# A change to a kernel

A Trainium2 kernel in Tile for eight cores. Each change is traced through the code before it is run; then its result is given, and at the end why.

## The inputs

From the reference program:

~~~python
D_MODEL = 1024
BATCH = 1
SEQ = 512
DEPTH = 1
N_Q_HEADS = 16
N_KV_HEADS = 4
HEAD_DIM = 64
WINDOW = 128
ATTN_BLOCK = WINDOW
SSD_EXPAND = 2
D_INNER = SSD_EXPAND * D_MODEL
SSD_HEAD_DIM = 64
N_SSD_HEADS = D_INNER // SSD_HEAD_DIM
N_SSD_GROUPS = 4
D_STATE = 128
SSD_CONV = 4
CHUNK = 128
D_FF = 2816
FFN_CONV = 3
EPS = 1e-5
NEG = -1e30
Q_DIM = N_Q_HEADS * HEAD_DIM
KV_DIM = N_KV_HEADS * HEAD_DIM
BC_DIM = N_SSD_GROUPS * D_STATE
XBC_DIM = D_INNER + 2 * BC_DIM
IN_SPLITS = (Q_DIM, KV_DIM, KV_DIM, D_INNER, XBC_DIM, N_SSD_HEADS, D_MODEL, D_MODEL)
IN_DIM = sum(IN_SPLITS)
kernel_name = "hybrid_swa_sink_ssd_convffn"
_drawn_inputs = setup_float32
def setup_float32(seed: int = 0) -> dict:
    key = jax.random.key(0)
    ks = jax.random.split(key, 24)
    f32 = jnp.float32
    nrm = lambda k, shape, scale: jax.random.normal(k, shape, f32) * scale
    dt0 = jnp.exp(jax.random.uniform(ks[9], (DEPTH, N_SSD_HEADS), f32,
                                     jnp.log(0.001), jnp.log(0.1)))
    return {
        "x": nrm(ks[0], (BATCH, SEQ, D_MODEL), 1.0),
        "norm1_w": 1.0 + nrm(ks[1], (DEPTH, D_MODEL), 0.02),
        "w_in": nrm(ks[2], (DEPTH, D_MODEL, IN_DIM), D_MODEL ** -0.5),
        "b_gate": nrm(ks[3], (DEPTH, 2 * D_MODEL), 0.02),
        "attn_sinks": nrm(ks[4], (DEPTH, N_Q_HEADS), 0.5),
        "w_attn_o": nrm(ks[5], (DEPTH, Q_DIM, D_MODEL), Q_DIM ** -0.5),
        "ssd_conv_w": nrm(ks[6], (DEPTH, SSD_CONV, XBC_DIM), SSD_CONV ** -0.5),
        "ssd_conv_b": nrm(ks[7], (DEPTH, XBC_DIM), 0.02),
        "dt_bias": dt0 + jnp.log(-jnp.expm1(-dt0)),
        "a_log": jnp.log(jax.random.uniform(ks[10], (DEPTH, N_SSD_HEADS), f32, 1.0, 16.0)),
        "d_skip": 1.0 + nrm(ks[11], (DEPTH, N_SSD_HEADS), 0.02),
        "ssd_norm_w": 1.0 + nrm(ks[12], (DEPTH, D_INNER), 0.02),
        "w_ssd_o": nrm(ks[13], (DEPTH, D_INNER, D_MODEL), D_INNER ** -0.5),
        "w_out": nrm(ks[14], (DEPTH, D_MODEL, D_MODEL), D_MODEL ** -0.5),
        "norm2_w": 1.0 + nrm(ks[15], (DEPTH, D_MODEL), 0.02),
        "w_up": nrm(ks[16], (DEPTH, D_MODEL, 2 * D_FF), D_MODEL ** -0.5),
        "ffn_conv_w": nrm(ks[17], (DEPTH, FFN_CONV, 2 * D_FF), FFN_CONV ** -0.5),
        "ffn_conv_b": nrm(ks[18], (DEPTH, 2 * D_FF), 0.02),
        "w_down": nrm(ks[19], (DEPTH, D_FF, D_MODEL), D_FF ** -0.5),
        "final_norm_w": 1.0 + nrm(ks[20], (D_MODEL,), 0.02),
    }
def setup_float32(seed=0):
    import zlib
    import numpy as np
    out = dict(_drawn_inputs(seed))
    spreads = {}
    factors = {'norm1_w': 3.161,
     'b_gate': 8.0,
     'attn_sinks': 28.496,
     'ssd_conv_b': 3.838,
     'd_skip': 62.704,
     'ssd_norm_w': 5.556,
     'norm2_w': 4.27,
     'ffn_conv_b': 4.311,
     'final_norm_w': 8.709}
    for name, (base, spread) in spreads.items():
        noise = np.random.default_rng([zlib.crc32(name.encode()), seed]).standard_normal(out[name].shape)
        drawn = base * np.exp(spread * noise) if base else spread * noise
        out[name] = __import__('jax').numpy.asarray(drawn.astype(out[name].dtype))
    for name, factor in factors.items():
        out[name] = (out[name] * factor).astype(out[name].dtype)
    return out
def setup_inputs():
    return {k: jnp.asarray(v).astype(jnp.bfloat16) for k, v in setup_float32(0).items()}
~~~

## The kernel

This version passes the check below.

~~~python
import numpy as np
import ml_dtypes
import concourse.bass as bass
from concourse import mybir
F32 = mybir.dt.float32
BF = mybir.dt.bfloat16
I32 = mybir.dt.int32
AF = mybir.ActivationFunctionType
ALU = mybir.AluOpType
AX = mybir.AxisListType
S = 512
D = 1024
EPS = 1e-5
NEG = -1e30
QOFF, KOFF, VOFF, ZOFF, XOFF = 0, 1024, 1280, 1536, 3584
BOFF, COFF, DTOFF, GAOFF, GSOFF = 5632, 6144, 6656, 6688, 7712
DFF = 2816
FT = ((0, 128), (128, 128), (256, 96))
NP = 2
PW = S // NP
CPP = PW // 128
def input_shard_spec():
    return {}
CA, CB, CS = 768, 788, 794
TABW = 802
def _table():
    i = np.arange(128)
    t = np.zeros((8, 128, TABW), np.float64)
    t[:, :, 0:128] = np.eye(128)
    t[:, :, 128:256] = i[:, None] <= i[None, :]
    t[:, :, 256:384] = i[:, None] > i[None, :]
    t[:, :, 384:512] = 1.0
    t[:, :, 512:640] = np.where(i[None, :] > i[:, None], 0.0, NEG)
    t[:, :, 640:768] = np.where(i[None, :] <= i[:, None], 0.0, NEG)
    for c in range(8):
        tiles = [2 * c, 2 * c + 1, 16 + c // 2, 20 + c // 2]
        for u, tl in enumerate(tiles):
            for tap in range(4):
                t[c, tap * 24 + tl, CA + 4 * u + tap] = 1.0
            t[c, 96 + tl, CA + 16 + u] = 1.0
        t[c, c, CB] = 0.5
        t[c, 8 + c, CB + 1] = 0.5
        t[c, 16 + 2 * c, CB + 2] = 1.0
        t[c, 17 + 2 * c, CB + 3] = 1.0
        t[c, 32 + c, CB + 4] = 0.5
        for r in range(8):
            t[c, :, CS + r] = 1.0 if r // 2 == c // 2 else 0.0
    return t.astype(ml_dtypes.bfloat16)
def kernel(tc, ins, outs):
    nc = tc.nc
    pid = nc.partition_id()
    kv = pid // 2
    G = [list(range(8))]
    tab_d = nc.inline_tensor(_table(), name="own_tab")
    from contextlib import ExitStack
    with ExitStack() as es:
        sb = es.enter_context(tc.sbuf_pool(name="sb", bufs=1))
        wk = es.enter_context(tc.sbuf_pool(name="wk", bufs=2))
        ps = es.enter_context(tc.psum_pool(name="ps", bufs=3))
        es.enter_context(tc.manual_schedule())
        _n = [0]
        def T(shape, dt=BF, name=None):
            _n[0] += 1
            return sb.tile(shape, dt, name=name or f"t{_n[0]}")
        def W(shape, dt, tag, bufs=2):
            _n[0] += 1
            return wk.tile(shape, dt, name=f"w{_n[0]}", tag=tag, bufs=bufs)
        def P(tag="A"):
            _n[0] += 1
            return ps.tile([128, 512], F32, name=f"p{_n[0]}", tag=tag, bufs={"A": 3, "B": 3, "C": 2}[tag])
        w_in = ins["w_in"][0].rearrange("(k p) c -> p k c", p=128)
        x_sb = T([128, 4, 1024], name="x_sb")
        x_r = ins["x"][0].rearrange("(a p) c -> p a c", p=128)
        cst = T([128, TABW], name="cst")
        ident, low, up, ones = (cst[:, 128 * i:128 * (i + 1)] for i in range(4))
        msk = cst[:, 512:768]
        sel = cst[:, CS:CS + 8]
        wq = T([128, 8, 128], name="wq")
        wkk = T([128, 8, 2, 64], name="wkk")
        wvdt = T([128, 8, 68], name="wvdt")
        wxs = T([128, 8, 256], name="wxs")
        wB = T([128, 8, 128], name="wB")
        wC = T([128, 8, 128], name="wC")
        wz = T([128, 8, 256], name="wz")
        wg = T([128, 8, 2, 128], name="wg")
        xo_sb = T([128, 4, 128], name="xo_sb")
        wao = T([128, 8, 128], name="wao")
        wso = T([128, 16, 128], name="wso")
        wout = T([128, 8, 128], name="wout")
        wu = T([128, 8, 2, 352], name="wu")
        wu_r = ins["w_up"][0].rearrange("(k p) c -> p k c", p=128)
        wd = [T([m, 8, 128], name=f"wd{i}") for i, (o, m) in enumerate(FT)]
        wd_r = ins["w_down"][0].rearrange("(r q) c -> q r c", q=352)
        my = bass.ds(pid * 128, 128)
        def ld(dst, src):
            nc.sync.dma_start(out=dst, in_=src)
        def ldv(dst, src):
            nc.gpsimd.dma_start(out=dst, in_=src)
        vecN = T([8, 128], name="vecN")
        vecA = T([120, 128], name="vecA")
        vecB = T([40, 128], name="vecB")
        vecF = T([8, 352], name="vecF")
        row = T([128, 16], name="row")
        fwb = T([128, 128], name="fwb")
        ld(x_sb[:, 0, :], x_r[:, 0, :])
        ld(x_sb[:, 1, :], x_r[:, 1, :])
        ld(cst[:], tab_d[bass.ds(pid, 1), :, :].rearrange("o p r -> (o p) r"))
        ld(x_sb[:, 2, :], x_r[:, 2, :])
        ld(x_sb[:, 3, :], x_r[:, 3, :])
        ldv(vecN[:], ins["norm1_w"][0].rearrange("(k p) -> k p", p=128))
        ldv(vecA[0:96, :], ins["ssd_conv_w"][0].rearrange("t (k p) -> (t k) p", p=128))
        ldv(vecA[96:120, :], ins["ssd_conv_b"][0].rearrange("(k p) -> k p", p=128))
        ld(row[:, 0:4], ins["dt_bias"][:, bass.ds(pid * 4, 4)].broadcast_to([128, 4]))
        ld(row[:, 4:8], ins["a_log"][:, bass.ds(pid * 4, 4)].broadcast_to([128, 4]))
        ld(row[:, 8:12], ins["d_skip"][:, bass.ds(pid * 4, 4)].broadcast_to([128, 4]))
        ld(row[:, 12:14], ins["attn_sinks"][:, bass.ds(pid * 2, 2)].broadcast_to([128, 2]))
        ld(wvdt[:, :, 0:64], w_in[:, :, bass.ds(kv * 64 + VOFF, 64)])
        ld(wvdt[:, :, 64:68], w_in[:, :, bass.ds(pid * 4 + DTOFF, 4)])
        ld(wq[:], w_in[:, :, my])
        ld(wkk[:, :, 0, :], w_in[:, :, bass.ds(kv * 64 + KOFF, 64)])
        ld(wB[:], w_in[:, :, bass.ds(kv * 128 + BOFF, 128)])
        ld(wC[:], w_in[:, :, bass.ds(kv * 128 + COFF, 128)])
        ld(wxs[:], w_in[:, :, bass.ds(pid * 256 + XOFF, 256)])
        ld(wz[:], w_in[:, :, bass.ds(pid * 256 + ZOFF, 256)])
        ld(wg[:, :, 0, :], w_in[:, :, bass.ds(pid * 128 + GAOFF, 128)])
        ld(wg[:, :, 1, :], w_in[:, :, bass.ds(pid * 128 + GSOFF, 128)])
        ld(wao[:], ins["w_attn_o"][0].rearrange("(k p) c -> p k c", p=128)[:, :, my])
        ld(xo_sb[:], x_r[:, :, my])
        ld(wso[:], ins["w_ssd_o"][0].rearrange("(k p) c -> p k c", p=128)[:, :, my])
        ld(wout[:], ins["w_out"][0].rearrange("(k p) c -> p k c", p=128)[:, :, my])
        ld(wu[:, :, 0, :], wu_r[:, :, bass.ds(pid * 352, 352)])
        ld(wu[:, :, 1, :], wu_r[:, :, bass.ds(pid * 352 + DFF, 352)])
        for i, (o, m) in enumerate(FT):
            ld(wd[i][:], wd_r[o:o + m, :, my])
        ldv(vecF[0:6, :], ins["ffn_conv_w"][0].rearrange("t (v c) -> (t v) c", v=2)[:, bass.ds(pid * 352, 352)])
        ldv(vecF[6:8, :], ins["ffn_conv_b"].rearrange("o (v c) -> (o v) c", v=2)[:, bass.ds(pid * 352, 352)])
        ldv(vecB[0:16, :], ins["b_gate"][0].rearrange("(k p) -> k p", p=128))
        ldv(vecB[16:32, :], ins["ssd_norm_w"][0].rearrange("(k p) -> k p", p=128))
        ldv(vecB[32:40, :], ins["norm2_w"][0].rearrange("(k p) -> k p", p=128))
        ldv(fwb[:], ins["final_norm_w"][my].unsqueeze(0).broadcast_to([128, 128]))
        xnT = T([128, 8, 512], name="xnT")
        v_sb = T([128, 4, 64], name="v_sb")
        qT = T([128, 2, 512], name="qT")
        kT = T([128, 512], name="kT")
        attnT = T([128, 512], name="attnT")
        dec = T([128, 4, 4, 128], name="dec")
        Eb = T([128, 4, 4, 128], name="Eb")
        diag = T([128, 4, 4, 128], name="diag")
        dgD = T([128, 2, 128], name="dgD")
        cbuf = T([128, 4, 515], name="cbuf")
        cout = T([128, 4, 512], name="cout")
        zs = T([128, 2, 512], name="zs")
        tg = T([128, 2, 512], name="tg")
        xoT = T([128, 512], F32, name="xoT")
        xow = T([128, 512], F32, name="xow")
        n1w = T([128, 8], F32, name="n1w")
        v1 = T([128, 20], F32, name="v1")
        v1b = T([128, 5], F32, name="v1b")
        v2 = T([128, 24], F32, name="v2")
        fdg = T([128, 6, 3, 128], name="fdg")
        hT = T([128, 512], F32, name="hT")
        hTb = T([128, 512], BF, name="hTb")
        ubuf = T([128, 6, 514], name="ubuf")
        rb = T([128, 14], F32, name="rb")
        negA = T([128, 4], F32, name="negA")
        dtr = T([128, 4, 4], F32, name="dtr")
        dta = T([128, 4, 4], F32, name="dta")
        dt = T([128, 4, 4], F32, name="dt")
        dA = T([128, 4, 4], F32, name="dA")
        dAb = T([128, 4, 4], BF, name="dAb")
        dcy = T([128, 2, 4, 4], F32, name="dcy")
        ss1 = T([128, 4], F32, name="ss1")
        rs1 = T([128, 4], F32, name="rs1")
        dgx = T([128, 4, 128], name="dgx")
        eps_t = T([128, 1], F32, name="eps_t")
        wz0 = T([128, 512], name="wz0")
        FW = 130
        at_all = [T([128, 8, CPP * FW], name=f"at_all{i}") for i in range(NP)]
        ssq_all = [T([128, 8, CPP], F32, name=f"ssq_all{i}") for i in range(NP)]
        y_all = [T([128, 8, 2, PW], name=f"y_all{i}") for i in range(NP)]
        cm_all = [T([128, 8, PW], name=f"cm_all{i}") for i in range(NP)]
        h_all = [T([128, 8, PW], name=f"h_all{i}") for i in range(NP)]
        hsq_all = [T([128, 8, CPP], F32, name=f"hsq_all{i}") for i in range(NP)]
        g_all = [[y_all[i][:, :, 0, :], y_all[i][:, :, 1, :], cm_all[i][0:96, :, :]] for i in range(NP)]
        shared = [t for i in range(NP) for t in (at_all[i], ssq_all[i], y_all[i], cm_all[i], h_all[i], hsq_all[i])]
        nc.vector.memset(wz0[:], 0.0)
        nc.vector.memset(eps_t[:], EPS)
        nc.scalar.preload_act_table_set("natural_log_exp_and_others")
        nc.gpsimd.memset(qT[:], 0.0)
        nc.gpsimd.memset(cbuf[:, :, 0:3], 0.0)
        nc.gpsimd.memset(ubuf[:, :, 0:2], 0.0)
        cc = es.enter_context(tc.collective(replica_groups=G, shared_outs=[t[:] for t in shared], sems=10 * NP + 2))
        sidx = [0]
        def ag(dst, src, pat="R p f -> S p R f"):
            s = cc.sems[sidx[0]]
            sidx[0] += 1
            inc = cc.remote_dma_broadcast_einops(dst, src, remote_sem=s, repeat=pat)
            cc.wait_inc(s, inc, acquire=[dst])
        pz = P("B")
        for _ in range(14):
            nc.tensor.matmul(pz[:], lhsT=wz0[:, 0:128], rhs=wz0[:], start=True, stop=True)
        def sumsq(a):
            junk = W([128, 1024], BF, "junk")
            if a % 2 == 0:
                nc.scalar.activation(junk[:], x_sb[:, a, :], AF.Square, accum_out=ss1[:, a:a + 1])
            else:
                nc.vector.scalar_tensor_tensor(junk[:], x_sb[:, a, :], 1.0, x_sb[:, a, :], op0=ALU.mult, op1=ALU.mult,
                                               accum_out=ss1[:, a:a + 1])
        def rstd1(e):
            sl = slice(2 * e, 2 * e + 2)
            nc.scalar.activation(rs1[:, sl], ss1[:, sl], AF.Ln, bias=eps_t[:, 0:1], scale=1.0 / D)
            nc.scalar.activation(rs1[:, sl], rs1[:, sl], AF.Exp, scale=-0.5)
            for a in (2 * e, 2 * e + 1):
                nc.vector.tensor_scalar(dgx[:, a, :], ident, rs1[:, a:a + 1], None, op0=ALU.mult)
        def transposes(e, mid=None):
            banks = []
            for kk in range(4):
                p = P("AB"[kk % 2])
                for q in range(2):
                    k = 2 * kk + q
                    for a in range(2):
                        nc.tensor.matmul(p[:, 256 * q + 128 * a:256 * q + 128 * a + 128],
                                         lhsT=x_sb[:, 2 * e + a, 128 * k:128 * k + 128], rhs=dgx[:, 2 * e + a, :],
                                         start=True, stop=True)
                banks.append(p)
            for n, kk in enumerate((0, 2, 1, 3)):
                if n == 2 and mid:
                    mid()
                for q in range(2):
                    k = 2 * kk + q
                    ps_, xs_ = banks[kk][:, 256 * q:256 * q + 256], xnT[:, k, 256 * e:256 * e + 256]
                    if kk < 2:
                        nc.scalar.activation(xs_, ps_, AF.Copy, scale=n1w[:, k:k + 1])
                    else:
                        nc.vector.tensor_scalar(xs_, ps_, n1w[:, k:k + 1], None, op0=ALU.mult)
        def proj(w_ap, i, tag="A"):
            p = P(tag)
            for k in range(8):
                nc.tensor.matmul(p[:, 0:PW], lhsT=w_ap(k), rhs=xnT[:, k, PW * i:PW * i + PW], start=(k == 0), stop=(k == 7))
            return p
        pvd = P("C")
        def vdt(e):
            for a in (2 * e, 2 * e + 1):
                for k in range(8):
                    nc.tensor.matmul(pvd[:, 128 * a:128 * a + 68], lhsT=xnT[:, k, 128 * a:128 * a + 128], rhs=wvdt[:, k, :],
                                     start=(k == 0), stop=(k == 7))
        def vdt2():
            pvd4 = pvd[:].rearrange("p (a c) -> p a c", a=4)
            nc.vector.tensor_tensor(dtr[:], pvd4[:, :, 64:68], rb[:, 0:4].unsqueeze(1).broadcast_to([128, 4, 4]), op=ALU.add)
            nc.vector.tensor_copy(v_sb[:], pvd4[:, :, 0:64])
            nc.scalar.activation(dta[:], dtr[:], AF.Abs)
            nc.scalar.activation(dta[:], dta[:], AF.Exp, scale=-1.0)
            nc.scalar.activation(dta[:], dta[:], AF.Ln, bias=1.0)
        def dts():
            nc.vector.scalar_tensor_tensor(dt[:], dtr[:], 0.0, dta[:], op0=ALU.max, op1=ALU.add)
            nc.vector.tensor_tensor(dA[:], dt[:], negA[:].unsqueeze(1).broadcast_to([128, 4, 4]), op=ALU.mult)
            nc.vector.tensor_copy(dAb[:], dA[:])
        def dcys():
            pds = P("C")
            dAf = dAb[:].rearrange("p c h -> p (c h)")
            nc.tensor.matmul(pds[:, 0:16], lhsT=up, rhs=dAf, start=True, stop=True)
            nc.tensor.matmul(pds[:, 16:32], lhsT=ones, rhs=dAf, start=True, stop=True)
            nc.scalar.activation(dcy[:].rearrange("p a c h -> p (a c h)"), pds[:, 0:32], AF.Exp)
        tris = {}
        def mktri(c, eng):
            tris[c] = W([128, 4, 128], BF, "tri", bufs=4)
            for h in range(4):
                eng.tensor_scalar(tris[c][:, h, :], low, dA[:, c, h:h + 1], None, op0=ALU.mult)
        def decays(c):
            p = P("B")
            nc.tensor.matmul(p[:], lhsT=up, rhs=tris[c][:].rearrange("p h l -> p (h l)"), start=True, stop=True)
            nc.scalar.activation(dec[:, c, :, :].rearrange("p h l -> p (h l)"), p[:], AF.Exp)
            if c > 0:
                pe = P("B")
                nc.tensor.matmul(pe[:], lhsT=ones, rhs=tris[c][:].rearrange("p h l -> p (h l)"), start=True, stop=True)
                nc.scalar.activation(Eb[:, c, :, :].rearrange("p j l -> p (j l)"), pe[:], AF.Exp)
        def qproj(i):
            cs = slice(PW * i, PW * i + PW)
            p = proj(lambda k: wq[:, k, :], i)
            for h in range(2):
                hs = slice(64 * h, 64 * h + 64)
                nc.scalar.activation(qT[hs, h, cs], p[hs, 0:PW], AF.Copy, scale=0.125)
        def kproj(i):
            cs = slice(PW * i, PW * i + PW)
            p = proj(lambda k: wkk[:, k, :, :].rearrange("p a b -> p (a b)"), i)
            nc.scalar.activation(kT[:, cs], p[:, 0:PW], AF.Copy)
        at = {}
        def scores(i):
            B = CPP
            mx = W([128, B, 2], F32, "mx")
            scs = []
            for bl in range(B):
                b = i * B + bl
                kw = 128 if b == 0 else 256
                sc = P("B")
                scv = sc[:, 0:2 * kw].rearrange("p (h k) -> p h k", h=2)
                for h in range(2):
                    nc.tensor.matmul(scv[:, h, :], lhsT=ident, rhs=msk[:, 256 - kw:256], start=True, stop=False)
                    nc.tensor.matmul(scv[:, h, :], lhsT=qT[:, h, 128 * b:128 * b + 128],
                                     rhs=kT[:, 128 * b + 128 - kw:128 * b + 128], start=False, stop=True)
                nc.vector.tensor_reduce(mx[:, bl, :], scv, axis=AX.X, op=ALU.max)
                scs.append(scv)
            ngm = W([128, B, 2], F32, "ngm")
            sink = rb[:, 12:14].unsqueeze(1).broadcast_to([128, B, 2])
            nc.vector.tensor_tensor(ngm[:], mx[:], sink, op=ALU.max)
            nc.vector.tensor_scalar(ngm[:], ngm[:], -1.0, None, op0=ALU.mult)
            sk = W([128, B, 2], F32, "sk")
            nc.vector.tensor_tensor(sk[:], ngm[:], sink, op=ALU.add)
            nc.scalar.activation(sk[:], sk[:], AF.Exp)
            pr = W([128, B, 2, 256], BF, "pr")
            den = W([128, B, 2], F32, "den")
            for bl in range(B):
                kw = 128 if i * B + bl == 0 else 256
                for h in range(2):
                    nc.scalar.activation(pr[:, bl, h, 0:kw], scs[bl][:, h, :], AF.Exp, bias=ngm[:, bl, h:h + 1],
                                         accum_out=den[:, bl, h:h + 1])
            at[i] = (sk, pr, den)
        def probs(i):
            B = CPP
            sk, pr, den = at[i]
            nc.vector.tensor_tensor(den[:], den[:], sk[:], op=ALU.add)
            rden = W([128, B, 2], F32, "rden")
            nc.vector.reciprocal(rden[:], den[:])
            dgs = []
            for bl in range(B):
                dg = W([128, 2, 128], BF, "dg")
                for h in range(2):
                    nc.vector.tensor_scalar(dg[:, h, :], ident, rden[:, bl, h:h + 1], None, op0=ALU.mult)
                dgs.append(dg)
            at[i] = (pr, dgs)
        def pv(i):
            pr, dgs = at[i]
            po = P("C")
            prTs = []
            for bl in range(CPP):
                b = i * CPP + bl
                nk = 1 if b == 0 else 2
                pt = P("B")
                ptv = pt[:, 0:256 * nk].rearrange("p (h t q) -> p h t q", h=2, t=nk)
                for h in range(2):
                    for t in range(nk):
                        nc.tensor.matmul(ptv[:, h, t, :], lhsT=pr[:, bl, h, 128 * t:128 * t + 128], rhs=dgs[bl][:, h, :],
                                         start=True, stop=True)
                prT = W([128, 2, 2, 128], BF, "prT")
                if bl == 0:
                    nc.vector.tensor_copy(prT[:, :, 0:nk, :], ptv)
                else:
                    nc.scalar.activation(prT[:, :, 0:nk, :], ptv, AF.Copy)
                prTs.append(prT)
            return po, prTs
        def pv2(i, po, prTs):
            for bl in range(CPP):
                b = i * CPP + bl
                nk = 1 if b == 0 else 2
                for h in range(2):
                    for t in range(nk):
                        nc.tensor.matmul(po[64 * h:64 * h + 64, 128 * bl:128 * bl + 128], lhsT=v_sb[:, b + 1 - nk + t, :],
                                         rhs=prTs[bl][:, h, t, :], start=(t == 0), stop=(t == nk - 1))
            nc.scalar.activation(attnT[:, PW * i:PW * i + PW], po[:, 0:PW], AF.Copy)
            ag(at_all[i][:, :, 0:PW], attnT[:, PW * i:PW * i + PW])
        pv1 = P("C")
        def tabN():
            nc.tensor.matmul(pv1[:, 0:8], lhsT=vecN[:], rhs=ident[0:8, 0:8], start=True, stop=True)
            nc.vector.tensor_copy(n1w[:], pv1[:, 0:8])
        def tab1():
            nc.tensor.matmul(pv1[:, 8:28], lhsT=vecA[:], rhs=cst[0:120, CA:CA + 20], start=True, stop=True)
            nc.vector.tensor_copy(v1[:], pv1[:, 8:28])
        def tab1b():
            nc.vector.tensor_copy(rb[:], row[:, 0:14])
            expA = W([128, 4], F32, "expA")
            nc.scalar.activation(expA[:], rb[:, 4:8], AF.Exp)
            nc.vector.tensor_scalar(negA[:], expA[:], -1.0, None, op0=ALU.mult)
            nc.vector.tensor_copy(wkk[:, :, 1, :], wkk[:, :, 0, :])
        def mkdiag(t, eng):
            for u in range(4):
                eng.tensor_scalar(diag[:, t, u, :], ident, v1[:, 4 * t + u:4 * t + u + 1], None, op0=ALU.mult)
        def mkD():
            for j in range(2):
                for e in range(2):
                    nc.vector.tensor_scalar(dgD[64 * e:64 * e + 64, j, :], ident[64 * e:64 * e + 64, :],
                                            rb[64 * e:64 * e + 64, 8 + 2 * j + e:9 + 2 * j + e], None, op0=ALU.mult)
        pv2s = []
        def tab2():
            p = P("C")
            for f, (o, m) in enumerate(FT):
                nc.tensor.matmul(p[0:m, 8 * f:8 * f + 8], lhsT=vecF[:, o:o + m], rhs=ident[0:8, 0:8], start=True, stop=True)
            nc.tensor.matmul(p[:, 24:29], lhsT=vecB[:], rhs=cst[0:40, CB:CB + 5], start=True, stop=True)
            pv2s.append(p)
        def tab2b():
            p = pv2s[0]
            for f, (o, m) in enumerate(FT):
                nc.vector.tensor_copy(v2[0:m, 8 * f:8 * f + 8], p[0:m, 8 * f:8 * f + 8])
            nc.vector.tensor_copy(v1b[:], p[:, 24:29])
        def mkfdg():
            for f, (o, m) in enumerate(FT):
                for v in range(2):
                    for u in range(3):
                        cc_ = 8 * f + 2 * u + v
                        nc.gpsimd.tensor_scalar(fdg[0:m, 3 * v + f, u, 0:m], ident[0:m, 0:m], v2[0:m, cc_:cc_ + 1], None, op0=ALU.mult)
        def tabx():
            p = P("C")
            for a in range(4):
                nc.tensor.matmul(p[:, 128 * a:128 * a + 128], lhsT=xo_sb[:, a, :], rhs=ident, start=True, stop=True)
            nc.vector.tensor_copy(xoT[:], p[:])
            nc.vector.tensor_scalar(xow[:], xoT[:], v1b[:, 4:5], 2.0, op0=ALU.mult, op1=ALU.mult)
        wts = [lambda k: wxs[:, k, 0:128], lambda k: wxs[:, k, 128:256], lambda k: wB[:, k, :], lambda k: wC[:, k, :]]
        def cproj(t, i, act=False):
            p = proj(wts[t], i)
            if act:
                nc.scalar.activation(cbuf[:, t, 3 + PW * i:3 + PW * i + PW], p[:, 0:PW], AF.Copy)
            else:
                nc.vector.tensor_copy(cbuf[:, t, 3 + PW * i:3 + PW * i + PW], p[:, 0:PW])
        def conv(t, i):
            pc = P()
            for u in range(4):
                nc.tensor.matmul(pc[:, 0:PW], lhsT=diag[:, t, u, :], rhs=cbuf[:, t, PW * i + u:PW * i + u + PW],
                                 start=(u == 0), stop=(u == 3))
            nc.scalar.activation(cout[:, t, PW * i:PW * i + PW], pc[:, 0:PW], AF.Silu, bias=v1[:, 16 + t:17 + t])
        def zproj(j, i):
            p = proj(lambda k: wz[:, k, 128 * j:128 * j + 128], i)
            nc.scalar.activation(zs[:, j, PW * i:PW * i + PW], p[:, 0:PW], AF.Silu)
        def gate(j, i, tag="A"):
            p = proj(lambda k: wg[:, k, j, :], i, tag)
            nc.scalar.activation(tg[:, j, PW * i:PW * i + PW], p[:, 0:PW], AF.Tanh, scale=0.5, bias=v1b[:, j:j + 1])
        def rsqrt(v, n):
            y = W([128, n], F32, "ny")
            sh = W([128, n], I32, "nsh")
            nc.vector.tensor_scalar(sh[:], v[:].bitcast(I32), 1, None, op0=ALU.arith_shift_right)
            nc.vector.tensor_scalar(y[:].bitcast(I32), sh[:], -1.0, 1597463007.0, op0=ALU.mult, op1=ALU.add)
            for _ in range(2):
                q = W([128, n], F32, "nq")
                nc.vector.scalar_tensor_tensor(q[:], y[:], -0.5, y[:], op0=ALU.mult, op1=ALU.mult)
                nc.vector.tensor_tensor(q[:], q[:], v[:], op=ALU.mult)
                y2 = W([128, n], F32, "ny2")
                nc.vector.scalar_tensor_tensor(y2[:], q[:], 1.5, y[:], op0=ALU.add, op1=ALU.mult)
                y = y2
            return y
        def rbd(rs, n):
            t = W([128, n, 128], BF, f"dgr{n}")
            for c in range(n):
                nc.vector.tensor_scalar(t[:, c, :], ident, rs[:, c:c + 1], None, op0=ALU.mult)
            return t
        def rbm(t, n):
            p = P("C")
            nc.tensor.matmul(p[:, 0:128 * n], lhsT=ones, rhs=t[:].rearrange("p n l -> p (n l)"), start=True, stop=True)
            return p
        def rbcast(rs, n):
            return rbm(rbd(rs, n), n)
        st8 = {}
        prevb, prevf = {}, {}
        def ssdA1(i):
            c0 = i * CPP
            nb = min(CPP, 3 - c0)
            p = P("B")
            for cl in range(CPP):
                cs = slice(128 * (c0 + cl), 128 * (c0 + cl) + 128)
                nc.tensor.matmul(p[:, 128 * cl:128 * cl + 128], lhsT=cout[:, 2, cs], rhs=cout[:, 3, cs], start=True, stop=True)
                if cl < nb:
                    nc.tensor.matmul(p[:, 256 + 128 * cl:384 + 128 * cl], lhsT=cout[:, 2, cs], rhs=ident, start=True, stop=True)
            cbm = W([128, CPP, 128], BF, "cbm")
            nc.vector.tensor_tensor(cbm[:], p[:, 0:256].rearrange("p (c l) -> p c l", c=CPP),
                                    low.unsqueeze(1).broadcast_to([128, CPP, 128]), op=ALU.mult)
            Bs = W([128, CPP, 128], BF, "Bs")
            nc.scalar.activation(Bs[:, 0:nb, :], p[:, 256:256 + 128 * nb].rearrange("p (c l) -> p c l", c=nb), AF.Copy)
            M = W([128, CPP, 4, 128], BF, "M", bufs=1)
            for cl in range(CPP):
                nc.vector.tensor_tensor(M[:, cl, :, :], dec[:, c0 + cl, :, :],
                                        cbm[:, cl, :].unsqueeze(1).broadcast_to([128, 4, 128]), op=ALU.mult)
            st8[i] = [Bs, M]
        def ssdA2(i):
            c0 = i * CPP
            nb = min(CPP, 3 - c0)
            p = P("B")
            for cl in range(CPP):
                for j in range(2):
                    nc.tensor.matmul(p[:, 256 * cl + 128 * j:256 * cl + 128 * j + 128],
                                     lhsT=cout[:, j, 128 * (c0 + cl):128 * (c0 + cl) + 128], rhs=ident, start=True, stop=True)
            xc = W([128, CPP, 4, 64], BF, "xc")
            nc.vector.tensor_tensor(xc[:], p[:].rearrange("p (c h e) -> p c h e", c=CPP, h=4),
                                    dt[:, c0:c0 + CPP, :].unsqueeze(3).broadcast_to([128, CPP, 4, 64]), op=ALU.mult)
            xcd = W([128, CPP, 4, 64], BF, "xcd")
            nc.vector.tensor_tensor(xcd[:, 0:nb], xc[:, 0:nb], dcy[:, 0, c0:c0 + nb, :].unsqueeze(3).broadcast_to([128, nb, 4, 64]),
                                    op=ALU.mult)
            st8[i] += [xc, xcd]
        def ssdB(i):
            py = P("A")
            pyv = py[:].rearrange("p (j l) -> p j l", j=2)
            for j in range(2):
                nc.tensor.matmul(pyv[:, j, :], lhsT=dgD[:, j, :], rhs=cout[:, j, PW * i:PW * i + PW], start=(j == 0), stop=False)
            for cl in range(CPP):
                c = i * CPP + cl
                ls = slice(128 * cl, 128 * cl + 128)
                Bs, M, xc, xcd = (t[:, cl] for t in st8[i])
                if c < 3:
                    pst = P("B")
                    nc.tensor.matmul(pst[:, 0:256], lhsT=Bs, rhs=xcd.rearrange("p h e -> p (h e)"), start=True, stop=True)
                    pn = W([128, 256], F32, "pn")
                    pb = W([128, 256], BF, "pb")
                    if c == 0:
                        nc.vector.tensor_copy(pb[:], pst[:, 0:256])
                        nc.scalar.activation(pn[:], pst[:, 0:256], AF.Copy)
                    else:
                        nc.vector.tensor_tensor(pn[:].rearrange("p (h e) -> p h e", h=4),
                                                prevf[c - 1][:].rearrange("p (h e) -> p h e", h=4),
                                                dcy[:, 1, c, :].unsqueeze(2).broadcast_to([128, 4, 64]), op=ALU.mult)
                        nc.vector.tensor_tensor(pb[:], pn[:], pst[:, 0:256], op=ALU.add)
                        if c < 2:
                            nc.vector.tensor_tensor(pn[:], pn[:], pst[:, 0:256], op=ALU.add)
                    prevf[c], prevb[c] = pn, pb
                for h in range(4):
                    j, e = divmod(h, 2)
                    nc.tensor.matmul(pyv[64 * e:64 * e + 64, j, ls], lhsT=xc[:, h, :], rhs=M[:, h, :],
                                     start=False, stop=False)
            return pyv
        def ssdB2(i, pyv):
            for cl in range(CPP):
                c = i * CPP + cl
                if c == 0:
                    continue
                ls = slice(128 * cl, 128 * cl + 128)
                CE = ces[c]
                for h in range(4):
                    j, e = divmod(h, 2)
                    nc.tensor.matmul(pyv[64 * e:64 * e + 64, j, ls], lhsT=prevb[c - 1][:, 64 * h:64 * h + 64], rhs=CE[:, h, :],
                                     start=False, stop=(cl == CPP - 1 and h >= 2))
        ces = {}
        def mkCE(i):
            for c in range(i * CPP, i * CPP + CPP):
                if c > 0:
                    ces[c] = W([128, 4, 128], BF, "CE")
                    nc.vector.tensor_tensor(ces[c][:], Eb[:, c, :, :],
                                            cout[:, 3, 128 * c:128 * c + 128].unsqueeze(1).broadcast_to([128, 4, 128]), op=ALU.mult)
        def ssdC(i, pyv):
            y = W([128, 2, PW], BF, "y")
            nc.vector.tensor_tensor(y[:], pyv, zs[:, :, PW * i:PW * i + PW], op=ALU.mult)
            sq = W([128, 2, PW], BF, "sq")
            nc.scalar.activation(sq[:], y[:], AF.Square)
            return y, sq
        def ssdD(i, y, sq):
            pss = P("C")
            for cl in range(CPP):
                for j in range(2):
                    nc.tensor.matmul(pss[:, cl:cl + 1], lhsT=sq[:, j, 128 * cl:128 * cl + 128], rhs=ones[:, 0:1],
                                     start=(j == 0), stop=(j == 1))
            ssq = W([128, CPP], F32, "ssq")
            nc.vector.tensor_copy(ssq[:], pss[:, 0:CPP])
            ag(ssq_all[i][:], ssq[:])
        def ssq_in(i, v):
            sm = W([128, CPP, 8], F32, "sm")
            nc.vector.tensor_tensor(sm[:], ssq_all[i][:].rearrange("p r c -> p c r"),
                                    sel.unsqueeze(1).broadcast_to([128, CPP, 8]), op=ALU.mult)
            st = W([128, CPP], F32, "st")
            nc.vector.tensor_reduce(st[:], sm[:], axis=AX.X, op=ALU.add)
            nc.vector.tensor_scalar(v, st[:], 1.0 / 512, EPS, op0=ALU.mult, op1=ALU.add)
        def hsq_in(i, v):
            st = W([128, CPP], F32, "sth")
            nc.vector.tensor_reduce(st[:], hsq_all[i][:].rearrange("p r c -> p c r"), axis=AX.X, op=ALU.add)
            nc.vector.tensor_scalar(v, st[:], 1.0 / D, EPS, op0=ALU.mult, op1=ALU.add)
        def ynorm(i, y, pR):
            yn = W([128, 2, PW], BF, "yn")
            for j in range(2):
                nc.vector.scalar_tensor_tensor(yn[:, j, :], y[:, j, :], v1b[:, 2 + j:3 + j], pR[:, 0:PW], op0=ALU.mult, op1=ALU.mult)
            ag(y_all[i][:], yn[:], "R p j f -> S p R j f")
        c1s = {}
        def mixA(i):
            cs = slice(PW * i, PW * i + PW)
            pa = P("C")
            for k in range(8):
                nc.tensor.matmul(pa[:, 0:PW], lhsT=wao[:, k, :], rhs=at_all[i][:, k, 0:PW], start=(k == 0), stop=(k == 7))
            c1s[i] = W([128, PW], F32, "c1")
            nc.vector.scalar_tensor_tensor(c1s[i][:], tg[:, 0, cs], 1.0, pa[:, 0:PW], op0=ALU.add, op1=ALU.mult)
        def mixB(i, mid=None):
            cs = slice(PW * i, PW * i + PW)
            pss = P("C")
            for k in range(16):
                if k == 10 and mid:
                    mid()
                nc.tensor.matmul(pss[:, 0:PW], lhsT=wso[:, k, :], rhs=y_all[i][:, k // 2, k % 2, :], start=(k == 0), stop=(k == 15))
            c2 = W([128, PW], F32, "c2")
            nc.vector.scalar_tensor_tensor(c2[:], tg[:, 1, cs], 1.0, pss[:, 0:PW], op0=ALU.add, op1=ALU.mult)
            cm = W([128, PW], BF, "cm")
            nc.vector.tensor_tensor(cm[:], c1s[i][:], c2[:], op=ALU.add)
            ag(cm_all[i][:], cm[:])
        def mixC(i):
            cs = slice(PW * i, PW * i + PW)
            pm = P("C")
            for k in range(8):
                nc.tensor.matmul(pm[:, 0:PW], lhsT=wout[:, k, :], rhs=cm_all[i][:, k, :], start=(k == 0), stop=(k == 7))
            hw = W([128, PW], BF, "hw")
            nc.vector.scalar_tensor_tensor(hw[:], pm[:, 0:PW], v1b[:, 4:5], xow[:, cs], op0=ALU.mult, op1=ALU.add)
            ag(h_all[i][:], hw[:])
            nc.vector.scalar_tensor_tensor(hT[:, cs], pm[:, 0:PW], 0.5, xoT[:, cs], op0=ALU.mult, op1=ALU.add)
            sq = W([128, PW], BF, "hsq")
            nc.scalar.activation(sq[:], hT[:, cs], AF.Square)
            hsqs[i] = sq
            nc.vector.tensor_copy(hTb[:, cs], hT[:, cs])
        hsqs = {}
        def mixD(i):
            sq = hsqs[i]
            ph = P("C")
            for cl in range(CPP):
                nc.tensor.matmul(ph[:, cl:cl + 1], lhsT=sq[:, 128 * cl:128 * cl + 128], rhs=ones[:, 0:1], start=True, stop=True)
            hs = W([128, CPP], F32, "hs")
            nc.vector.tensor_copy(hs[:], ph[:, 0:CPP])
            ag(hsq_all[i][:], hs[:])
        Rs = {}
        def ffnR(i, pR):
            Rs[i] = W([128, PW], F32, "R")
            nc.scalar.activation(Rs[i][:], pR, AF.Copy)
        def upm(f, v, i, tag="A"):
            o, m = FT[f]
            p = P(tag)
            for k in range(8):
                nc.tensor.matmul(p[0:m, 0:PW], lhsT=wu[:, k, v, o:o + m], rhs=h_all[i][:, k, :], start=(k == 0), stop=(k == 7))
            return p
        def upe(f, v, i, p):
            o, m = FT[f]
            nc.vector.tensor_tensor(ubuf[0:m, 3 * v + f, 2 + PW * i:2 + PW * i + PW], p[0:m, 0:PW], Rs[i][0:m, :], op=ALU.mult)
        def up_(f, v, i, tag="A"):
            upe(f, v, i, upm(f, v, i, tag))
        def fconv(f, i, send=True):
            o, m = FT[f]
            pc = P("B")
            for v in (1, 0):
                for u in range(3):
                    nc.tensor.matmul(pc[0:m, PW * v:PW * v + PW], lhsT=fdg[0:m, 3 * v + f, u, 0:m],
                                     rhs=ubuf[0:m, 3 * v + f, PW * i + u:PW * i + u + PW], start=(u == 0), stop=(u == 2))
            sg = W([128, PW], BF, "sg")
            nc.scalar.activation(sg[0:m, :], pc[0:m, PW:2 * PW], AF.Silu, bias=v2[0:m, 8 * f + 7:8 * f + 8])
            gg = W([128, PW], BF, "gg", bufs=4)
            nc.vector.scalar_tensor_tensor(gg[0:m, :], pc[0:m, 0:PW], v2[0:m, 8 * f + 6:8 * f + 7], sg[0:m, :],
                                           op0=ALU.add, op1=ALU.mult)
            if send:
                ag(g_all[i][f], gg[0:m, :])
            return gg[0:m, :]
        def down1(c, fs_, p=None):
            i, cl = divmod(c, CPP)
            if p is None:
                p = P("B")
                nc.tensor.matmul(p[:, 0:128], lhsT=hTb[:, 128 * c:128 * c + 128], rhs=ident, start=True, stop=False)
            for f in fs_:
                for r in range(8):
                    nc.tensor.matmul(p[:, 0:128], lhsT=g_all[i][f][:, r, 128 * cl:128 * cl + 128], rhs=wd[f][:, r, :],
                                     start=False, stop=(f == 2 and r == 7))
            return p
        def down2(c, p):
            i, cl = divmod(c, CPP)
            fin = W([128, FW], BF, "fin")
            jk = W([128, 128], BF, "jk")
            fs = W([128, 1], F32, "fs")
            nc.scalar.activation(jk[:], p[:, 0:128], AF.Square, accum_out=fs[:])
            nc.vector.tensor_tensor(fin[:, 0:128], p[:, 0:128], fwb[:], op=ALU.mult)
            nc.vector.tensor_copy(fin[:, 128:129], fs[:])
            nc.vector.tensor_tensor(fin[:, 129:130], fs[:], fin[:, 128:129], op=ALU.subtract)
            ag(f_all(c), fin[:])
        def f_all(c):
            i, cl = divmod(c, CPP)
            return at_all[i][:, :, FW * cl:FW * cl + FW]
        def outp(c, eng):
            fa = f_all(c)
            st = W([128, 1], F32, "st1")
            nc.vector.tensor_reduce(st[:], fa[:, :, 128:130], axis=AX.XY, op=ALU.add)
            rs = W([128, 1], F32, "rso")
            nc.scalar.activation(rs[:], st[:], AF.Ln, bias=eps_t[:, 0:1], scale=1.0 / D)
            nc.scalar.activation(rs[:], rs[:], AF.Exp, scale=-0.5)
            ot = xnT[:, 2 * c:2 * c + 2, :].rearrange("p a (r f) -> p (a r) f", f=128)
            nc.vector.tensor_scalar(ot, fa[:, :, 0:128], rs[:, 0:1], None, op0=ALU.mult)
            eng.dma_start(out=outs[0][0][128 * c:128 * c + 128, :], in_=ot.rearrange("p r f -> p (r f)"))
        pool, vec = nc.gpsimd, nc.vector
        sumsq(0)
        sumsq(1)
        rstd1(0)
        tabN()
        sumsq(2)
        sumsq(3)
        tab1()
        mkdiag(2, pool)
        mkdiag(3, pool)
        mkdiag(0, pool)
        mkdiag(1, pool)
        transposes(0, lambda: rstd1(1))
        transposes(1)
        vdt(0)
        tab1b()
        tab2()
        vdt(1)
        vdt2()
        qproj(0)
        kproj(0)
        dts()
        mktri(0, vec)
        mktri(1, vec)
        mktri(2, pool)
        mktri(3, pool)
        tab2b()
        scores(0)
        mkfdg()
        dcys()
        cproj(2, 0)
        decays(0)
        cproj(3, 0)
        probs(0)
        decays(1)
        cproj(0, 0)
        a0 = pv(0)
        mkD()
        decays(2)
        cproj(1, 0)
        decays(3)
        conv(2, 0)
        pv2(0, *a0)
        conv(3, 0)
        zproj(0, 0)
        conv(0, 0)
        ssdA1(0)
        zproj(1, 0)
        conv(1, 0)
        mkCE(0)
        cproj(2, 1, act=True)
        ssdA2(0)
        cproj(3, 1, act=True)
        py0 = ssdB(0)
        cproj(0, 1, act=True)
        ssdB2(0, py0)
        y0 = ssdC(0, py0)
        conv(2, 1)
        cproj(1, 1)
        ssdD(0, *y0)
        conv(3, 1)
        conv(0, 1)
        v0 = W([128, CPP], F32, "v0")
        ssq_in(0, v0[:])
        rs0 = rsqrt(v0, CPP)
        zproj(0, 1)
        conv(1, 1)
        zproj(1, 1)
        ynorm(0, y0[0], rbcast(rs0, CPP))
        ssdA1(1)
        gate(0, 0)
        mixA(0)
        mkCE(1)
        gate(1, 0)
        ssdA2(1)
        tabx()
        qproj(1)
        mixB(0)
        py1 = ssdB(1)
        kproj(1)
        ssdB2(1, py1)
        y1 = ssdC(1, py1)
        scores(1)
        ssdD(1, *y1)
        mixC(0)
        gate(0, 1)
        gate(1, 1)
        probs(1)
        mixD(0)
        a1 = pv(1)
        u0 = upm(0, 0, 0)
        pv2(1, *a1)
        u1 = upm(0, 1, 0)
        v4 = W([128, 2 * CPP], F32, "v4")
        ssq_in(1, v4[:, 0:CPP])
        hsq_in(0, v4[:, CPP:2 * CPP])
        dg4 = rbd(rsqrt(v4, 2 * CPP), 2 * CPP)
        u2 = upm(1, 0, 0)
        pR = rbm(dg4, 2 * CPP)
        ynorm(1, y1[0], pR)
        ffnR(0, pR[:, PW:2 * PW])
        u3 = upm(1, 1, 0, "B")
        upe(0, 0, 0, u0)
        upe(0, 1, 0, u1)
        mixA(1)
        upe(1, 0, 0, u2)
        upe(1, 1, 0, u3)
        fconv(0, 0)
        up_(2, 0, 0)
        mixB(1)
        fconv(1, 0)
        up_(2, 1, 0)
        d0 = down1(0, (0,))
        g2 = fconv(2, 0, send=False)
        d1 = down1(1, (0,))
        mixC(1)
        ag(g_all[0][2], g2)
        d0 = down1(0, (1,), d0)
        d1 = down1(1, (1,), d1)
        mixD(1)
        vh = W([128, CPP], F32, "v0")
        hsq_in(1, vh[:])
        dgh = rbd(rsqrt(vh, CPP), CPP)
        u0 = upm(0, 0, 1)
        u1 = upm(0, 1, 1)
        u2 = upm(1, 0, 1)
        ffnR(1, rbm(dgh, CPP)[:, 0:PW])
        d0 = down1(0, (2,), d0)
        d1 = down1(1, (2,), d1)
        upe(0, 0, 1, u0)
        upe(0, 1, 1, u1)
        upe(1, 0, 1, u2)
        down2(0, d0)
        down2(1, d1)
        up_(1, 1, 1)
        fconv(0, 1)
        up_(2, 0, 1)
        fconv(1, 1)
        up_(2, 1, 1)
        fconv(2, 1)
        nc.scalar.preload_act_table_set("natural_log_exp_and_others")
        d2 = down1(2, (0,))
        d3 = down1(3, (0,))
        d2 = down1(2, (1,), d2)
        d3 = down1(3, (1,), d3)
        outp(0, nc.sync)
        outp(1, nc.sync)
        down2(2, down1(2, (2,), d2))
        down2(3, down1(3, (2,), d3))
        outp(2, nc.sync)
        outp(3, nc.scalar)
~~~

## The check

Each version is built for the chip and then run in the instruction-level simulator with its race detector on. The run must end, and the outputs must be finite and agree with the reference within bounds. A version can fail by a data race, a semaphore race, a deadlock, NaN or inf, wrong values, a read of memory that it has not written, or a refusal by the build. The simulator fills memory that was never written with NaN and refuses most reads of bytes that still belong to an earlier tile. Tile gives a tile its slot at its first write; tiles of one tag take their slots in the order in which the code first writes them, while other ready work may be reordered; a deadlock over slots is found when the kernel is built.

## Change 1, to the kernel above

~~~diff
--- before.py
+++ after.py
@@ -33,7 +33,7 @@
     t[:, :, 512:640] = np.where(i[None, :] > i[:, None], 0.0, NEG)
     t[:, :, 640:768] = np.where(i[None, :] <= i[:, None], 0.0, NEG)
     for c in range(8):
-        tiles = [2 * c, 2 * c + 1, 16 + c // 2, 20 + c // 2]
+        tiles = [2 * c, 2 * c + 1, 16 + 4 * (c % 2) + c // 2]
         for u, tl in enumerate(tiles):
             for tap in range(4):
                 t[c, tap * 24 + tl, CA + 4 * u + tap] = 1.0
@@ -79,8 +79,7 @@
         wkk = T([128, 8, 2, 64], name="wkk")
         wvdt = T([128, 8, 68], name="wvdt")
         wxs = T([128, 8, 256], name="wxs")
-        wB = T([128, 8, 128], name="wB")
-        wC = T([128, 8, 128], name="wC")
+        wbc = T([128, 8, 128], name="wbc")
         wz = T([128, 8, 256], name="wz")
         wg = T([128, 8, 2, 128], name="wg")
         xo_sb = T([128, 4, 128], name="xo_sb")
@@ -118,20 +117,13 @@
         ld(wvdt[:, :, 64:68], w_in[:, :, bass.ds(pid * 4 + DTOFF, 4)])
         ld(wq[:], w_in[:, :, my])
         ld(wkk[:, :, 0, :], w_in[:, :, bass.ds(kv * 64 + KOFF, 64)])
-        ld(wB[:], w_in[:, :, bass.ds(kv * 128 + BOFF, 128)])
-        ld(wC[:], w_in[:, :, bass.ds(kv * 128 + COFF, 128)])
+        ld(wbc[:], w_in[:, :, bass.ds((pid % 2) * (COFF - BOFF) + kv * 128 + BOFF, 128)])
         ld(wxs[:], w_in[:, :, bass.ds(pid * 256 + XOFF, 256)])
         ld(wz[:], w_in[:, :, bass.ds(pid * 256 + ZOFF, 256)])
         ld(wg[:, :, 0, :], w_in[:, :, bass.ds(pid * 128 + GAOFF, 128)])
         ld(wg[:, :, 1, :], w_in[:, :, bass.ds(pid * 128 + GSOFF, 128)])
         ld(wao[:], ins["w_attn_o"][0].rearrange("(k p) c -> p k c", p=128)[:, :, my])
         ld(xo_sb[:], x_r[:, :, my])
-        ld(wso[:], ins["w_ssd_o"][0].rearrange("(k p) c -> p k c", p=128)[:, :, my])
-        ld(wout[:], ins["w_out"][0].rearrange("(k p) c -> p k c", p=128)[:, :, my])
-        ld(wu[:, :, 0, :], wu_r[:, :, bass.ds(pid * 352, 352)])
-        ld(wu[:, :, 1, :], wu_r[:, :, bass.ds(pid * 352 + DFF, 352)])
-        for i, (o, m) in enumerate(FT):
-            ld(wd[i][:], wd_r[o:o + m, :, my])
         ldv(vecF[0:6, :], ins["ffn_conv_w"][0].rearrange("t (v c) -> (t v) c", v=2)[:, bass.ds(pid * 352, 352)])
         ldv(vecF[6:8, :], ins["ffn_conv_b"].rearrange("o (v c) -> (o v) c", v=2)[:, bass.ds(pid * 352, 352)])
         ldv(vecB[0:16, :], ins["b_gate"][0].rearrange("(k p) -> k p", p=128))
@@ -145,9 +137,9 @@
         attnT = T([128, 512], name="attnT")
         dec = T([128, 4, 4, 128], name="dec")
         Eb = T([128, 4, 4, 128], name="Eb")
-        diag = T([128, 4, 4, 128], name="diag")
+        diag = T([128, 3, 4, 128], name="diag")
         dgD = T([128, 2, 128], name="dgD")
-        cbuf = T([128, 4, 515], name="cbuf")
+        cbuf = T([128, 3, 515], name="cbuf")
         cout = T([128, 4, 512], name="cout")
         zs = T([128, 2, 512], name="zs")
         tg = T([128, 2, 512], name="tg")
@@ -189,7 +181,7 @@
         nc.gpsimd.memset(qT[:], 0.0)
         nc.gpsimd.memset(cbuf[:, :, 0:3], 0.0)
         nc.gpsimd.memset(ubuf[:, :, 0:2], 0.0)
-        cc = es.enter_context(tc.collective(replica_groups=G, shared_outs=[t[:] for t in shared], sems=10 * NP + 2))
+        cc = es.enter_context(tc.collective(replica_groups=G, shared_outs=[t[:] for t in shared], sems=11 * NP + 2))
         sidx = [0]
         def ag(dst, src, pat="R p f -> S p R f"):
             s = cc.sems[sidx[0]]
@@ -403,7 +395,7 @@
                 nc.tensor.matmul(p[:, 128 * a:128 * a + 128], lhsT=xo_sb[:, a, :], rhs=ident, start=True, stop=True)
             nc.vector.tensor_copy(xoT[:], p[:])
             nc.vector.tensor_scalar(xow[:], xoT[:], v1b[:, 4:5], 2.0, op0=ALU.mult, op1=ALU.mult)
-        wts = [lambda k: wxs[:, k, 0:128], lambda k: wxs[:, k, 128:256], lambda k: wB[:, k, :], lambda k: wC[:, k, :]]
+        wts = [lambda k: wxs[:, k, 0:128], lambda k: wxs[:, k, 128:256], lambda k: wbc[:, k, :]]
         def cproj(t, i, act=False):
             p = proj(wts[t], i)
             if act:
@@ -415,7 +407,14 @@
             for u in range(4):
                 nc.tensor.matmul(pc[:, 0:PW], lhsT=diag[:, t, u, :], rhs=cbuf[:, t, PW * i + u:PW * i + u + PW],
                                  start=(u == 0), stop=(u == 3))
-            nc.scalar.activation(cout[:, t, PW * i:PW * i + PW], pc[:, 0:PW], AF.Silu, bias=v1[:, 16 + t:17 + t])
+            if t == 2:
+                bc = W([128, PW], BF, "bc")
+                nc.scalar.activation(bc[:], pc[:, 0:PW], AF.Silu, bias=v1[:, 18:19])
+                ag(y_all[i][:, :, 0, :], bc[:])
+            else:
+                nc.scalar.activation(cout[:, t, PW * i:PW * i + PW], pc[:, 0:PW], AF.Silu, bias=v1[:, 16 + t:17 + t])
+        def bcin(i):
+            nc.vector.tensor_copy(cout[:, 2:4, PW * i:PW * i + PW], y_all[i][:, bass.ds(kv * 2, 2), 0, :])
         def zproj(j, i):
             p = proj(lambda k: wz[:, k, 128 * j:128 * j + 128], i)
             nc.scalar.activation(zs[:, j, PW * i:PW * i + PW], p[:, 0:PW], AF.Silu)
@@ -675,7 +674,6 @@
         sumsq(3)
         tab1()
         mkdiag(2, pool)
-        mkdiag(3, pool)
         mkdiag(0, pool)
         mkdiag(1, pool)
         transposes(0, lambda: rstd1(1))
@@ -688,50 +686,54 @@
         qproj(0)
         kproj(0)
         dts()
+        mktri(3, pool)
         mktri(0, vec)
         mktri(1, vec)
-        mktri(2, pool)
-        mktri(3, pool)
-        tab2b()
-        scores(0)
-        mkfdg()
         dcys()
         cproj(2, 0)
         decays(0)
-        cproj(3, 0)
+        scores(0)
+        mktri(2, vec)
+        decays(1)
+        tab2b()
+        cproj(0, 0, act=True)
+        decays(2)
         probs(0)
-        decays(1)
-        cproj(0, 0)
-        a0 = pv(0)
-        mkD()
-        decays(2)
         cproj(1, 0)
         decays(3)
+        a0 = pv(0)
         conv(2, 0)
+        pool.memset(wso[:, 0, 0:1], 0.0)
+        ld(wso[:], ins["w_ssd_o"][0].rearrange("(k p) c -> p k c", p=128)[:, :, my])
+        ld(wout[:], ins["w_out"][0].rearrange("(k p) c -> p k c", p=128)[:, :, my])
+        ld(wu[:, :, 0, :], wu_r[:, :, bass.ds(pid * 352, 352)])
+        ld(wu[:, :, 1, :], wu_r[:, :, bass.ds(pid * 352 + DFF, 352)])
+        for i, (o, m) in enumerate(FT):
+            ld(wd[i][:], wd_r[o:o + m, :, my])
+        mkfdg()
         pv2(0, *a0)
-        conv(3, 0)
         zproj(0, 0)
         conv(0, 0)
-        ssdA1(0)
+        mkD()
         zproj(1, 0)
         conv(1, 0)
+        bcin(0)
+        cproj(2, 1, act=True)
+        ssdA1(0)
         mkCE(0)
-        cproj(2, 1, act=True)
+        conv(2, 1)
         ssdA2(0)
-        cproj(3, 1, act=True)
+        cproj(0, 1, act=True)
         py0 = ssdB(0)
-        cproj(0, 1, act=True)
+        cproj(1, 1, act=True)
         ssdB2(0, py0)
         y0 = ssdC(0, py0)
-        conv(2, 1)
-        cproj(1, 1)
+        conv(0, 1)
         ssdD(0, *y0)
-        conv(3, 1)
-        conv(0, 1)
         v0 = W([128, CPP], F32, "v0")
         ssq_in(0, v0[:])
         rs0 = rsqrt(v0, CPP)
-        zproj(0, 1)
+        bcin(1)
         conv(1, 1)
         zproj(1, 1)
         ynorm(0, y0[0], rbcast(rs0, CPP))
@@ -782,10 +784,10 @@
         g2 = fconv(2, 0, send=False)
         d1 = down1(1, (0,))
         mixC(1)
-        ag(g_all[0][2], g2)
         d0 = down1(0, (1,), d0)
         d1 = down1(1, (1,), d1)
         mixD(1)
+        ag(g_all[0][2], g2)
         vh = W([128, CPP], F32, "v0")
         hsq_in(1, vh[:])
         dgh = rbd(rsqrt(vh, CPP), CPP)
~~~

### Trace

1. The hunks in order.
   - `_table`: three tiles per core, the third being `16 + 4 * (c % 2) + c // 2`.
   - `wB` and `wC` become one `wbc`, with one load at a rank-dependent column.
   - The loads of `wso`, `wout`, `wu` and `wd` leave the preamble.
   - `diag` and `cbuf` shrink from 4 to 3 in their second dimension.
   - The semaphore count goes from `10 * NP + 2` to `11 * NP + 2`.
   - `wts` has three entries.
   - `conv` with `t == 2` writes a new tag `bc` and broadcasts it into `y_all[i][:, :, 0, :]`. `bcin` copies two ranks' slices into `cout[:, 2:4]`.
   - `mkdiag(3, pool)` goes.
   - The main sequence is reordered from `qproj(0)` to `ynorm(0, ...)`, with a `pool.memset` on `wso` and the moved loads.
   - `ag(g_all[0][2], g2)` moves behind `mixD(1)`.

2. Table and weights. For core 5, `c // 2` = 2 and the tile is 16+4+2 = 22. Conv-weight tiles 16..19 are B and 20..23 are C, so core 5 takes C of group 2. The load starts at 1·512 + 2·128 + 5632 = 6400 = COFF + 256, the same tile. For core 4 the tile is 18 and the column 5888 = BOFF + 256. The bias for u=2 goes to column CA+18, which `tab1` places in `v1[:, 18]`; conv reads `bias=v1[:, 18:19]`. Columns 12..15 and 19 of `v1` now hold zeros, and no remaining line reads them. This agrees.

3. Does `bcin` collect the right two slices? For pids 4 and 5, kv = 2, so `bass.ds(kv * 2, 2)` selects ranks 4 and 5: B then C of group 2. They land in `cout[:, 2]` and `cout[:, 3]`, which `ssdA1` uses as B and C. Source and destination are both [128, 2, 256]. A VectorE copy between SBUF operands is legal, with partitions coming from dim 0.

4. Semaphores. Per i the `ag` calls are at, bc, ssq, y, cm, h, hsq and three g: 10, so 20 for two halves. `down2` adds four, giving 24. The constant is 11·2+2 = 24, and each call takes its own `cc.sems[sidx[0]]`, so no semaphore is shared.

5. `y_all[i]` now has three tenants: bc, then yn, then g. Could a peer's yn land before this core's `bcin(i)` has read bc? A peer's `ynorm(0)` needs `ssq_in(0)`, which needs ssq from every core. This core sends ssq after `ssdD(0)`, whose input comes from `pyv`, whose matmuls use M and Bs built from `cout[:, 2:4]`. So `bcin(0)` completes before this core's ssq leaves. The chain for i=1 is the same. The g broadcasts still follow the peers' `mixB`, through cm, `mixC` and h.

6. Moved `ag(g_all[0][2], g2)`: its destination is `cm_all[0][0:96]`, last read by `mixC(0)`. It is read next by `down1(0, (2,), d0)`, still later in the code. The order of `sidx` is common to all cores. `mixD(1)` takes no `gg` tile, so g2 survives `mixD(1)`.

7. Moved loads: `pool.memset(wso[:, 0, 0:1], 0.0)` and then `ld(wso[:], ...)` write the same bytes. They are two writes of one tile, which dependency tracking orders. First readers are `mixB(0)` for `wso`, `mixC(0)` for `wout`, `upm(0, 0, 0)` for `wu` and `down1` for `wd`, all later in the code.

8. PSUM slots. Tag B has three. `decays(0)` uses one, `scores(0)` two, `decays(1)` two. The score tiles' last readers are the Exp activations inside `scores`, which depend only on earlier work, so `decays(1)` does not need anything behind it. Tag C: `pds` of `dcys` can follow `pvd`, already drained by `vdt2`, while `tab2`'s tile stays live to `tab2b`. `po` is first written in `pv2(0)`, after `tab2b`. No cycle appears. `tri` has four buffers for four tiles, so the order 3, 0, 1, 2 is harmless.

9. Each reordered block against its old set of calls, to see whether every producer survived.
   - Second-half cproj: (2,1), (0,1) and (1,1) are present.
   - Second-half conv: (2,1), (0,1) and (1,1) are present, each behind its cproj.
   - `mkD`, `mkfdg` and `tab2b` are present.
   - zproj: the old sequence had (0,0), (1,0), (0,1) and (1,1). The new one has `zproj(0, 0)`, `zproj(1, 0)` and `zproj(1, 1)`. The hunk has `-        zproj(0, 1)` where it puts `+        bcin(1)`, and no added line carries `zproj(0, 1)`.

10. Is the call present outside the hunk? The header says 54 new lines. Counting from `qproj(0)` to `ynorm(0, ...)` gives 54, so nothing is hidden inside. The unchanged part after it runs `ssdA1(1)`, `gate(0, 0)`, `mixA(0)` and so on, with no zproj. The last hunk adds only the moved `ag`.

11. Who else writes `zs[:, 0, 256:512]`? The only writer of `zs` is the Silu in `zproj`: `zs[:, j, PW * i:PW * i + PW]`. With (j, i) = (0, 1) gone, the bytes for j=0, columns 256..511 have no writer. No memset touches `zs`; those in the code cover `wz0`, `eps_t`, `qT`, `cbuf`, `ubuf` and now `wso`.

12. The reader is `y1 = ssdC(1, py1)`, which executes `tensor_tensor(y[:], pyv, zs[:, :, PW * i:PW * i + PW], op=ALU.mult)` with i=1, over [128, 2, 256]. Half of the operand, 256 elements per partition at j=0, was never written. Those bytes hold the NaN fill. If it were let through, y at j=0 would be NaN, then sq, then the ssq sent to all cores, then `ynorm(1)` and the second half of the output.

13. Weighing. The routing of B and C, the reuse of `y_all`, the semaphore count and the moved loads all close on printed lines. The lost `zproj(0, 1)` is certain on every schedule: `ssdC(1)` multiplies by SBUF bytes that nothing wrote. The expected failure is a read of never-written memory, met at that vector instruction; NaN in the outputs is the same fault seen later. No build refusal or deadlock was found that would come first.

Verdict before the run: it reads memory that it has not written, or goes out of bounds (chance of passing: 3 in 100).

### Result

The version read memory that it had not written, or went out of bounds.

~~~text
concourse.bass_interp.WorkerFailure: Worker process crashed during simulation: 1 (exit code 1), 2 (exit code 1), 3 (exit code 1), 4 (exit code 1), 5 (exit code 1), 6 (exit code 1), 7 (exit code 1), 8 (exit code 1)
Worker 1 raised RuntimeError: Attempt to read data for sbuf tensor zs_175 (id: 40) accessed memory that's partially uninitialized
(The other workers' errors are in this exception's `raised`, and on stderr.)
~~~

## Trying a fix

Steps 9 to 12 found it: the message's `zs_175`, "partially uninitialized", is the tile `zs` that `ssdC(1, py1)` reads, lacking `zs[:, 0, 256:512]`. The repair must supply `zproj(0, 1)`; its former place before `conv(1, 1)` keeps the old order of tag A tiles there.

~~~diff
--- before.py
+++ after.py
@@ -735,4 +735,5 @@
         rs0 = rsqrt(v0, CPP)
         bcin(1)
+        zproj(0, 1)
         conv(1, 1)
         zproj(1, 1)
~~~

The restored call writes the missing half of `zs` before `ssdC(1, py1)` multiplies by it. It takes one more tag A tile, drained by its own Silu, so no slot cycle arises, and it adds no semaphore. The main risk is a fault in code after the first failure, such as the reuse of `y_all[1]`; the chain from `bcin(1)` through ssq to the peers' `ynorm(1)` orders that, so passing is likely. Chance of passing: 90 in 100.

The patched version passed the check.

The run confirms that the restored call removes the refused read and that nothing it hid fails the check; the version was not run on a chip. The patch cures the fault, since the missing z gate is computed. The try called the missing part half of `zs`; it is a quarter of the tile, `zs[:, 0, 256:512]`, and half of what `ssdC(1, py1)` reads. It gives up no part of the change. Another place before `ssdC(1, py1)`, such as beside `zproj(1, 1)`, would supply the same bytes. No run tested the other hunks one by one.

## Why change 1 failed

The rule is that every byte a `tensor_tensor` reads must have been written first; it comes from the check. Before the change, one `zproj` call for each pair of j and half covered the whole tile.

A chip would be harmed too, by the code: the z gate of that quarter would never be computed, so `y` would be multiplied by whatever the SBUF bytes held (not run).

The trace in hindsight. The forecast before the first run was right. Step 9 decided it by matching the surviving `zproj` calls against the old four; steps 10 to 12 hold, and show that no other line writes the missing part and which line reads it. The semaphore count of step 4, 24 against 24, holds as well. The patched version passes, so in the simulator the reuse of `y_all`, the moved loads and the PSUM slots, taken together with the rest of the change, gave no fault.

To carry over. When a long call sequence is reordered, list every (tile, half) call before and after, and match each against the slice its reader takes, because one dropped call leaves part of a shared buffer unwritten.
